# A change to a kernel

A Trainium2 kernel in Tile. Each change is traced through the code before it is run; then its result is given, and at the end why.

## The inputs

From the reference program:

~~~python
D_MODEL = 1024
BATCH = 1
SEQ = 256
DEPTH = 2
CTX_LEN = 256
GRID_W = 64
F32 = jnp.float32
NORM_EPS = 1e-6
N_BRANCH = 4
BRANCH_W = D_MODEL // N_BRANCH
A_HD = 64
A_HEADS = BRANCH_W // A_HD
A_W = A_HEADS * A_HD
A_DECAY_R = 32
A_AAA_R = 32
A_GATE_R = 64
A_GN_EPS = 64e-5
A_COLS = (A_W, A_W, A_W, A_DECAY_R, A_DECAY_R, A_AAA_R, A_AAA_R, A_GATE_R)
A_IN = sum(A_COLS)
B_DK = 64
B_DV = 64
B_HEADS = BRANCH_W // B_DV
B_QK = B_HEADS * B_DK
B_VW = B_HEADS * B_DV
B_CONV = 7
B_CHUNK = 64
B_COLS = (B_QK, B_QK, B_VW, B_HEADS, B_HEADS, B_HEADS, B_HEADS, B_VW)
B_IN = sum(B_COLS)
C_DV = 64
C_HEADS = BRANCH_W // C_DV
C_DK = C_DV // 2
C_QK = C_HEADS * C_DK
C_VW = C_HEADS * C_DV
C_GATE_R = 16
C_GATE_NORM = 16.0
C_CHUNK = 64
C_COLS = (C_QK, C_QK, C_VW, C_GATE_R, C_GATE_R, C_VW)
C_IN = sum(C_COLS)
D_HD = 64
D_HEADS = BRANCH_W // D_HD
D_KV_HEADS = 2
WINDOW = 128
BLOCK = 128
ROPE_BASE = 10000.0
D_COLS = (D_HEADS * D_HD, D_KV_HEADS * D_HD, D_KV_HEADS * D_HD)
~~~

The reference program's inputs, by name, type and shape:

~~~text
x: float32 [1, 256, 1024]
c: float32 [1, 1024]
ctx: float32 [1, 256, 1024]
c_ctx: float32 [1024]
ada_w: float32 [2, 1024, 6144]
ada_b: float32 [2, 6144]
norm_g: float32 [2, 4, 1024]
w_in: float32 [2, 1024, 7408]
gate_b: float32 [2, 4, 1024]
w_branch: float32 [2, 4, 256, 1024]
w_out: float32 [2, 1024, 1024]
rwkv_mu: float32 [2, 960]
rwkv_w0: float32 [2, 2, 256]
rwkv_w2: float32 [2, 2, 32, 256]
rwkv_a0: float32 [2, 2, 256]
rwkv_a2: float32 [2, 2, 32, 256]
rwkv_g2: float32 [2, 64, 256]
rwkv_kk: float32 [2, 256]
rwkv_ka: float32 [2, 256]
rwkv_rk: float32 [2, 4, 64]
rwkv_ln_g: float32 [2, 256]
rwkv_ln_b: float32 [2, 256]
gdn_conv: float32 [2, 7, 768]
gdn_a_log: float32 [2, 2, 4]
gdn_dt_bias: float32 [2, 2, 4]
gdn_norm_g: float32 [2, 64]
gla_gw2: float32 [2, 2, 16, 128]
gla_gb: float32 [2, 2, 128]
gla_norm_g: float32 [2, 64]
attn_sink: float32 [2, 4]
ffn_w1: float32 [2, 1024, 5632]
ffn_w2: float32 [2, 2816, 1024]
~~~

## The kernel

This version passes the check below. Parts that the changes do not touch are left out, as marked.

~~~python
import numpy as np
from contextlib import ExitStack, contextmanager
import concourse.bass as bass
import concourse.tile as tile
from concourse import mybir
F32 = mybir.dt.float32
F32R = mybir.dt.float32r
ACTF = mybir.ActivationFunctionType
ALU = mybir.AluOpType
AX = mybir.AxisListType
MARKS = None
PSUM = bass.MemoryType.PSUM
DRAM = bass.MemoryType.DRAM
D = 1024
WB = {"m": (2, 1, 1), "f": (2, 2, 2), "s": (6, 2, 0)}
T = 512
KD = 8
DEPTH = 2
FH = 2816
# ... lines 20 to 24 left out
R_CONV, R_NG0, R_NG2, R_GB, R_GLAB, R_GDNG, R_GLAG, R_DT, R_AL = 26, 68, 76, 84, 116, 118, 119, 120, 121
# ... lines 26 to 95 left out
def bc(ap, shape, axis):
    return ap.unsqueeze(axis).to_broadcast(shape)
class Kern:
    def __init__(self, tc, A, out, dbg=None):
        self.tc, self.nc, self.A, self.out, self.dbgd = tc, tc.nc, A, out, dbg or {}
        self.es = ExitStack()
        self.uid = 0
        self.last = None
    def nm(self, s="t"):
        self.uid += 1
        return f"{s}_{self.uid}"
# ... lines 107 to 109 left out
    def pool(self, name, bufs=1, space=None, es=None, side=None):
        kw = {} if space is None else {"space": space}
        if side:
            kw["side"] = side
        if space is None or space == PSUM:
            kw["reuse_waits"] = "tile"
        return (es or self.es).enter_context(self.tc.tile_pool(name=self.nm(name), bufs=bufs, **kw))
# ... lines 117 to 133 left out
    def act(self, out, in_, func, bias=0.0, scale=1.0, acc=None):
        kw = {} if acc is None else {"accum_out": acc}
        return self.nc.scalar.activation(out=out, in_=in_, func=func, bias=bias, scale=scale, **kw)
    def sig(self, out, in_, nbias=0.0, scale=1.0, shift=0.0):
        self.act(out, in_, ACTF.Exp, scale=-scale, bias=nbias)
        self.act(out, out, ACTF.Ln, bias=1.0)
        self.act(out, out, ACTF.Exp, scale=-1.0, bias=shift)
    def cp(self, out, in_, scale=1.0):
        return self.nc.scalar.activation(out=out, in_=in_, func=ACTF.Copy, scale=scale)
    def tt(self, out, a, b, op=ALU.mult, eng=None):
        return (eng or self.nc.vector).tensor_tensor(out=out, in0=a, in1=b, op=op)
    def ts(self, out, a, s1, s2=None, op0=ALU.mult, op1=None, eng=None):
        kw = {} if op1 is None else {"op1": op1}
        return (eng or self.nc.vector).tensor_scalar(out=out, in0=a, scalar1=s1, scalar2=s2, op0=op0, **kw)
    def stt(self, out, a, s, b, op0=ALU.mult, op1=ALU.mult):
        return self.nc.vector.scalar_tensor_tensor(out=out, in0=a, scalar=s, in1=b, op0=op0, op1=op1)
    def mm(self, out, lhsT, rhs, start=True, stop=True, skip=False):
        self.last = self.nc.tensor.matmul(out, lhsT=lhsT, rhs=rhs, start=start, stop=stop, skip_group_check=skip)
    def mmT(self, out, in_, idn):
# ... lines 153 to 162 stand in the diff
        for k in ("idn", "ones"):
            self.const(k, self.cst)
        self.zero = self.cst.tile([128, 128], F32R, name="zero")
        nc.gpsimd.memset(self.zero.bitcast(F32), 0.0)
        self.wp = self.pool("wp", 3)
        self.dram = self.pool("dram", 1, DRAM)
# ... lines 169 to 174 left out
    def load_params(self, l, pool, tmp):
# ... lines 176 to 179 left out
        def rows(r, src, n):
            dm(out=PR[r:r + n, :], in_=src.rearrange("(r p) -> r p", p=128))
# ... lines 182 to 202 left out
        P = pool.tile([128, 128], F32, name=self.nm("P"))
        nc.vector.tensor_copy(P, pt[:, 0:128])
        Q = pool.tile([128, 64], F32, name=self.nm("Q"))
# ... lines 206 to 210 left out
        self.P, self.Q = P, Q
    def shift_mix(self, ps, mi, out, q0, tmp, rows=128):
# ... lines 213 to 216 left out
        src = ps[0:rows, 0:n * 256].rearrange("p (s t) -> p s t", t=256)
# ... lines 218 to 224 left out
        self.act(out, in_, ACTF.Ln, bias=self.eps(eps, out), scale=scale)
        self.act(out, out, ACTF.Exp, scale=-0.5)
# ... lines 227 to 240 left out
    def tri_inverse(self, st, TT, tmp, step=lambda n=1: None):
# ... lines 242 to 294 left out
        for d in range(2):
            for p in range(2):
                r = p * 64 + 32 * d
                for b in range(2):
                    o = TT(d, b)[r:r + 32, :, q_of(1 - d)]
                    src = pw[r:r + 32, b * 8:b * 8 + 8, :]
# ... lines 301 to 304 left out
    def rwkv(self, l, getp, misc, y, full, other=lambda: None):
        nc, P, Q = self.nc, self.P, self.Q
        q0 = 0 if full else 256
        qs = 0 if full else 4
        c3 = lambda z: z.rearrange("p (n i) -> p n i", i=64)
        fl = lambda z: z.rearrange("p n i -> p (n i)")
        rws = [slice(0, 64), slice(64, 128)]
        with ExitStack() as es:
            main = self.pool("rw", 1, es=es)
            AR = main.tile([128, 2, 2, 8, 2, 64], F32, name=self.nm("AR"))
            XR = main.tile([128, 2, 2, 2, 8, 64], F32, name=self.nm("XR"))
# ... lines 316 to 337 left out
            for b in range(2):
# ... lines 339 to 356 left out
                for d in range(2):
# ... lines 358 to 372 left out
                    lo, hi = slice(0, 64), slice(1, 65)
# ... lines 374 to 388 left out
                    pr = c3(self.ps())
                    for p in range(2):
                        rw, ro = rws[p], rws[1 - p]
                        stn = lambda n: BK[rw, n, p:p + 2, :].rearrange("p m i -> p (m i)")
                        XL = tmp.tile([128, 8, 64], F32, tag="XL", name=self.nm("XL"), bufs=2)
                        for hf in range(2):
# ... lines 395 to 397 left out
                            for n4 in range(4):
                                n = hf * 4 + n4
                                self.mm(pp[:, n4, 0:mc], stn(n), AR[rw, d, b, n, 0:mc])
                            self.tt(XL[:, h4], pp[:, :, 0], bc(rmask[:, d, 0], [128, 4, 64], 1))
                            if mc == 2:
                                self.tt(XR[:, d, b, p, h4], pp[:, :, 1], bc(rmask[:, d, 1], [128, 4, 64], 1))
                        self.tri_put(st, d, b, p, XL[rw])
                        for n in range(8):
                            self.mm(pr[rw, n], XL[ro, n], Vo[ro, b, n])
                        pt = c3(self.ps())
                        for n in range(8):
                            self.mmT(pt[:, n], stn(n), self.c["idn"][rw, rw])
                        self.cp(BKt[:, d, b, p], pt)
                    self.cp(R0[:, d, b], pr)
                qq = slice(q0, T)
                self.tt(kds[0][:, qq], kds[0][:, qq], kds[1][:, qq], ALU.add, eng=nc.gpsimd)
                self.stt(kds[0][:, qq], kds[0][:, qq], P[:, R_RK + b:R_RK + b + 1], r[:, qq])
# ... lines 415 to 419 left out
            step = self.side(og)
            e2 = ExitStack()
            t2 = self.pool("rwi", 1, es=e2)
            self.mark("rtri%d" % l)
            self.tri_inverse(st, lambda d, b: TT[:, d, b], t2, step)
# ... lines 425 to 434 stand in the diff
                for d in range(2):
                    with HP():
                        n = ORD[d][s]
                        UV = ch.tile([128, 2, 2, 64], F32, tag=f"UV{d}", name=self.nm("UV"))
                        for p in range(2):
                            nc.gpsimd.tensor_copy(UV[rws[1 - p], :, p], Vo[rws[1 - p], :, n])
# ... lines 441 to 453 stand in the diff
                        nc.vector.tensor_copy(UV[0:64, :, 0], pu[0:64])
# ... lines 455 to 461 stand in the diff
                            ei = n if d == 0 else (7 if n == 0 else n - 1)
                            Zn = ch.tile([128, 2, 64], F32, tag=f"Z{d}", name=self.nm("Z"))
                            for b in range(2):
                                if s == 0:
                                    self.ts(Zn[:, b], pz[:, b], E[:, d, b, ei:ei + 1])
                                else:
                                    self.stt(Zn[:, b], pz[:, b], E[:, d, b, ei:ei + 1], ZE[d][:, b], ALU.mult, ALU.add)
                            Z[d] = Zn
                            if s < 6:
                                n2 = ORD[d][s + 1]
                                e2i = n2 if d == 0 else (7 if n2 == 0 else n2 - 1)
# ... lines 473 to 488 stand in the diff
            sg = o1.tile([64, 512], F32, name=self.nm("sg"))
# ... lines 490 to 497 stand in the diff
                self.act(sq[:, sl], pd[:, sl], ACTF.Square)
                pq = self.ps()
                self.mm(pq[:, sl], self.c["ones"], sq[:, sl])
                self.rsq(sq[:, sl], pq[:, sl], 1.0 / 64, GN_EPS)
                self.tt(ysb[:, sl], pd[:, sl], sq[:, sl])
                self.ts(ysb[:, sl], ysb[:, sl], P[:, R_LNG + b:R_LNG + b + 1], P[:, R_LNB + b:R_LNB + b + 1], ALU.mult, ALU.add)
                self.tt(ysb[:, sl], ysb[:, sl], bon[:, b, sl], ALU.add, eng=nc.gpsimd)
                pg = self.ps()
                self.mm(pg[:, sl], g2[:, 128 * b:128 * b + 128], sg[:, sl])
                self.tt(ysb[:, sl], pg[:, sl], ysb[:, sl])
                nc.sync.dma_start(out=y[:, b], in_=ysb[:, sl])
            e3.close()
            step(1000)
    def gdn(self, l, getp, misc, sg, y, full, other=lambda: None):
        nc, P, Q = self.nc, self.P, self.Q
        q0 = 0 if full else 256
        qs = 0 if full else 4
        with ExitStack() as es:
            main = self.pool("gd", 1, es=es)
# ... lines 517 to 528 left out
            qi = main.tile([128, 2, 2, 512], F32, name=self.nm("qi"))
            el = main.tile([128, 2, 2, 8], F32, name=self.nm("el"))
            st = self.tri_begin()
            At = main.tile([128, 2, 2, 8, 64], F32, name=self.nm("At"))
            TK = main.tile([128, 8, 8], F32, name=self.nm("TK"))
# ... lines 534 to 558 left out
            pc = self.ps()[:, 0:64].rearrange("p (m n c) -> p m n c", m=4, c=2)
# ... lines 560 to 567 left out
            def conv(nme, blk, out, qq):
# ... lines 569 to 573 left out
                src = ps[:, 0:n * 256].rearrange("p (s t) -> p s t", t=256)
# ... lines 575 to 583 left out
            def norm(b, w, qq):
                z = QK[:, b, w, qq:T]
                sq = tmp.tile([128, 512], F32, tag="sq", name=self.nm("sq"))
# ... lines 587 to 604 left out
            for b in range(2):
                for src, dst, sc in ((v2[:, b], Vt[:, b], 1.0), (QK[:, b, 0], kt[:, b], 1.0)):
                    pv = self.ps().rearrange("p (n e) -> p n e", e=64)
                    for n in range(8):
                        for p in range(2):
                            rw = slice(64 * p, 64 * p + 64)
                            self.mm(pv[rw, n], src[rw, 64 * n:64 * n + 64], self.c["idn"][rw, rw])
                    self.cp(dst, pv, scale=sc)
            for b in range(2):
                Dm = []
                for d in range(2):
                    pb = self.ps().rearrange("p (n i) -> p n i", i=64)
                    for n in range(8):
                        for p in range(2):
                            rw = slice(64 * p, 64 * p + 64)
# ... lines 620 to 633 left out
                for hf in range(2):
                    pr = self.ps().rearrange("p (n m i) -> p n m i", m=2, i=64)
                    mc = 2 if (full or hf) else 1
                    for n4 in range(4):
                        n = 4 * hf + n4
                        for p in range(2):
                            rw = slice(64 * p, 64 * p + 64)
                            tk = slice(64 * n, 64 * n + 64)
                            self.mm(pr[rw, n4, 0:mc], QK[rw, b, 0, tk], QK[rw, b, 0:mc, tk])
                    for d in range(2):
                        for n4 in range(4):
                            n = 4 * hf + n4
                            self.stt(Sm[:, d, n], pr[:, n4, 0], nB[:, n, 2 * d + b:2 * d + b + 1], Dm[d][:, n])
                        if mc == 2:
                            self.tt(At[:, d, b, 4 * hf:4 * hf + 4], pr[:, :, 1], Dm[d][:, 4 * hf:4 * hf + 4])
# ... lines 649 to 655 left out
            t2 = self.pool("gdi", 1, es=e2)
            self.mark("gtri%d" % l)
            TT = main.tile([128, 2, 2, 8, 64], F32, name=self.nm("TT"))
            nc.gpsimd.memset(TT.rearrange("p d b n i -> p (d b n i)"), 0.0)
            self.tri_inverse(st, lambda d, b: TT[:, d, b], t2, lambda: step(2))
            e2.close()
# ... lines 662 to 670 stand in the diff
                for d in range(2):
                    with HP():
                        n = ORD[d][s]
                        tk = slice(64 * n, 64 * n + 64)
                        So = St[d]
                        rws = [slice(0, 64), slice(64, 128)]
# ... lines 677 to 696 stand in the diff
                            Sn = ch.tile([128, 2, 64], F32, tag=f"S{d}", name=self.nm("S"))
                            for b in range(2):
                                if s == 0:
                                    nc.vector.tensor_copy(Sn[:, b], pz[:, b])
                                else:
# ... lines 702 to 733 stand in the diff
        qs = 0 if full else 4
# ... lines 735 to 741 stand in the diff
            nc.gpsimd.memset(gw[64:96], 0.0)
            for d in range(2):
                nc.sync.dma_start(out=gw[64 + 16 * d:80 + 16 * d, 128 * d:128 * d + 128], in_=self.A["gla_gw2"][l, d])
            qf = main.tile([128, 2, 512], F32, name=self.nm("qf"))
            kf = main.tile([128, 2, 512], F32, name=self.nm("kf"))
            kft = main.tile([128, 2, 4, 128], F32, name=self.nm("kft"))
            E = main.tile([128, 2, 8], F32, name=self.nm("E"))
            AS = main.tile([128, 4, 4, 128], F32, name=self.nm("AS"))
            fl = lambda z: z.rearrange("p n i -> p (n i)")
            c3 = lambda z: z.rearrange("p (n i) -> p n i", i=64)
            for d in range(2):
                pz = self.ps()
                self.mm(pz, gw[64:96, 128 * d:128 * d + 128], misc[64:96])
                gb = P[:, R_GLAB + d:R_GLAB + d + 1]
                e = tmp.tile([128, 512], F32, tag="e", name=self.nm("e"))
                mn = tmp.tile([128, 512], F32, tag="mn", name=self.nm("mn"))
                self.act(e, pz, ACTF.Abs, bias=gb)
                self.ts(mn, pz, gb, 0.0, ALU.add, ALU.min)
                self.act(e, e, ACTF.Exp, scale=-1.0)
                self.act(e, e, ACTF.Ln, bias=1.0)
                D1 = tmp.tile([128, 8, 65], F32, tag="D1", name=self.nm("D1"))
                self.tt(D1[:, :, 1:65], c3(mn), c3(e), ALU.subtract)
                mid = 32 if d == 0 else 30
                nc.vector.tensor_reduce(out=D1[:, :, 0], in_=D1[:, :, 1:mid + 2], axis=AX.X, op=ALU.add, negate=True)
                Fc = tmp.tile([128, 8, 65], F32, tag="Fc", name=self.nm("Fc"))
                nc.vector.tensor_tensor_scan(out=fl(Fc), data0=smask, data1=fl(D1), initial=0.0, op0=ALU.mult, op1=ALU.add)
# ... lines 768 to 770 left out
                self.act(fl(EN), fl(Fc), ACTF.Exp, scale=-1.0 / 16)
                G = tmp.tile([128, 8], F32, tag="G", name=self.nm("G"))
                self.tt(G[:, 0:7], Fc[:, 0:7, 64], Fc[:, 1:8, 0], ALU.subtract)
                self.tt(G[:, 7:8], Fc[:, 7, 64:65], Fc[:, 0, 0:1], ALU.subtract)
                self.act(E[:, d], G, ACTF.Exp, scale=1.0 / 16)
                lo, hi = slice(0, 64), slice(1, 65)
                EI, EK = ((EP[:, :, hi], EN[:, :, hi]), (EN[:, :, lo], EP[:, :, lo]))[d]
                self.stt(c3(qf[:, d])[:, qs:8], c3(q)[:, qs:8], float(32 ** -0.5), EI[:, qs:8])
                self.tt(c3(kf[:, d]), c3(k), EK)
                pt = self.ps()
                for t4 in range(4):
                    self.mmT(pt[:, 128 * t4:128 * t4 + 128], kf[:, d, 128 * t4:128 * t4 + 128], self.c["idn"])
                self.cp(kft[:, d].rearrange("p t c -> p (t c)"), pt)
                yield
            t0 = q0 // 128
            for h in range(4):
                hw = slice(32 * h, 32 * h + 32)
                for d in range(2):
                    pa = self.ps().rearrange("p (t i) -> p t i", i=128)
                    for t4 in range(t0, 4):
                        tk = slice(128 * t4, 128 * t4 + 128)
                        self.mm(pa[:, t4], kf[hw, d, tk], qf[hw, d, tk])
                    m = bc(lmask[:, d], [128, 4 - t0, 128], 1)
                    if d == 0:
                        self.tt(AS[:, h, t0:4], pa[:, t0:4], m)
                    else:
                        a2 = tmp.tile([128, 4, 128], F32, tag="a2", name=self.nm("a2"))
# ... lines 798 to 812 stand in the diff
                    n = ORD[d][s]
                    Zo = Z[d]
                    cr = slice(64 * (n % 2), 64 * (n % 2) + 64)
                    if s < 7:
                        pz = self.ps("Z")
                        for h in range(4):
                            self.mm(pz[32 * h:32 * h + 32, 0:64], kft[cr, d, n // 2, 32 * h:32 * h + 32],
                                    vt[cr, n // 2, 64 * h:64 * h + 64])
                        ei = n if d == 0 else (7 if n == 0 else n - 1)
                        Zn = tmp.tile([128, 64], F32, tag=f"Z{d}", name=self.nm("Z"), bufs=3)
                        if s == 0:
                            self.ts(Zn, pz[:, 0:64], E[:, d, ei:ei + 1])
                        else:
                            self.stt(Zn, pz[:, 0:64], E[:, d, ei:ei + 1], ZE[d], ALU.mult, ALU.add)
                        Z[d] = Zn
                        if s < 6:
                            n2 = ORD[d][s + 1]
                            e2i = n2 if d == 0 else (7 if n2 == 0 else n2 - 1)
# ... lines 831 to 845 stand in the diff
        with ExitStack() as es:
            main = self.pool("at", 1, es=es)
            tmp = self.pool("att", 2, es=es)
            qx, k, vt = yield from load(main, tmp)
            perm = self.const("perm", main)
            cos, sin = self.const("cos", main), self.const("sin", main)
            amask = self.const("amask", main).rearrange("p (d i) -> p d i", d=2)
            sink = main.tile([128, 4], F32, name=self.nm("sink"))
            nc.sync.dma_start(out=sink, in_=self.A["attn_sink"][l].partition_broadcast(128))
            lat = slice(256, 512)
            yy = main.tile([128, 2, 512], F32, name=self.nm("yy"))
            for z in (k[:, lat], qx[:, 0, lat], qx[:, 1, lat]):
                pr = self.ps()
                self.mm(pr[:, 0:256], perm, z)
                t1 = tmp.tile([128, 256], F32, tag="t1", name=self.nm("t1"))
                self.tt(t1, pr[:, 0:256], sin)
                self.tt(z, z, cos, eng=nc.gpsimd)
                self.tt(z, z, t1, ALU.add, eng=nc.gpsimd)
            yield
            sc = 64 ** -0.5
            units = [(h, t4, 256 if t4 < 2 else 512) for t4 in range(0 if full else 2, 4) for h in range(4)]
            for h, t4, nk in units:
                g, a = h // 2, h % 2
                rw = slice(64 * g, 64 * g + 64)
                pS = self.ps("S")
                self.mm(pS[:, 0:nk], qx[rw, a, 128 * t4:128 * t4 + 128], k[rw, 0:nk], stop=(nk == 256), skip=True)
                if nk == 512:
                    o = 384 if t4 == 2 else 256
                    self.mm(pS[:, o:o + 128], self.c["idn"], amask[:, t4 - 2], start=False, stop=True, skip=True)
                m = tmp.tile([128, 6], F32, tag="m", name=self.nm("m"))
                nc.vector.tensor_reduce(out=m[:, 0:1], in_=pS[:, 0:nk], axis=AX.X, op=ALU.max)
                self.ts(m[:, 1:2], m[:, 0:1], sc, sink[:, h:h + 1], ALU.mult, ALU.max)
                self.ts(m[:, 2:3], m[:, 1:2], -1.0)
                Pm = tmp.tile([128, 512], F32, tag="P", name=self.nm("P"))
                self.act(Pm[:, 0:nk], pS[:, 0:nk], ACTF.Exp, bias=m[:, 2:3], scale=sc, acc=m[:, 3:4])
                self.act(m[:, 4:5], sink[:, h:h + 1], ACTF.Exp, bias=m[:, 2:3])
                self.tt(m[:, 3:4], m[:, 3:4], m[:, 4:5], ALU.add)
                nc.vector.reciprocal(m[:, 5:6], m[:, 3:4])
                self.ts(Pm[:, 0:nk], Pm[:, 0:nk], m[:, 5:6])
# ... lines 885 to 888 left out
                self.cp(PT[:, 0:nk], pT[:, 0:nk])
                if h == 0:
                    po = self.ps("O")
                orw = slice(64 * a, 64 * a + 64)
                for j in range(nk // 128):
                    self.mm(po[orw, 128 * g:128 * g + 128], vt[:, j, 64 * g:64 * g + 64], PT[:, 128 * j:128 * j + 128],
                            start=(j == 0), stop=(j == nk // 128 - 1))
                if h == 3:
                    nc.vector.tensor_copy(yy[:, :, 128 * t4:128 * t4 + 128], po[:, 0:256].rearrange("p (g c) -> p g c", g=2))
                yield
# ... lines 899 to 908 stand in the diff
        return [wp.tile([128, 1024], F32R, tag=g + f, name=self.nm(g), bufs=WB[f][1]) for g in ("whi", "wlo")]
    def wraw(self, pieces, f):
        wp = self.wps if f == "s" else self.wp
        raw = wp.tile([128, 1024], F32, tag="raw" + f, name=self.nm("raw"), bufs=WB[f][0])
        for dst, src in pieces:
            self.nc.sync.dma_start(out=dst(raw), in_=src)
# ... lines 915 to 928 stand in the diff
        for k in range(KD):
            self.mm(pd[:, 0:n], h3[:, k], hh[:, k, ts], start=(k == 0), stop=False)
            self.mm(pd[:, 0:n], h3[:, k], hl[:, k, ts], start=False, stop=False)
            self.mm(pd[:, 0:n], l3[:, k], hh[:, k, ts], start=False, stop=(k == KD - 1))
        return pd
    def dense_t(self, w, nk, c0, n, hh, hl, tiles, per, fs="m"):
        pds = {t: self.ps("t") for t in tiles}
        for kp in range(nk // per):
            f = fs[kp % len(fs)]
            src = w[kp * per * 128:(kp + 1) * per * 128, c0:c0 + n] if isinstance(c0, int) else None
            v = lambda z: z[:, 0:per * n].rearrange("p (k c) -> p k c", c=n)
            if src is not None:
                pieces = [(v, src.rearrange("(k p) c -> p k c", p=128))]
            else:
                pieces, o = [], 0
                for a, m in c0:
                    s = w[kp * per * 128:(kp + 1) * per * 128, a:a + m].rearrange("(k p) c -> p k c", p=128)
                    pieces.append((lambda z, o=o, m=m: v(z)[:, :, o:o + m], s))
                    o += m
            raw = self.wraw(pieces, f)
            hi, lo = self.wparts(f)
            self.split(hi[:, 0:per * n], lo[:, 0:per * n], raw[:, 0:per * n])
            for kk in range(per):
                k = kp * per + kk
                for t in tiles:
                    tk = slice(128 * t, 128 * t + 128)
                    a, z = k == 0, k == nk - 1
                    self.mm(pds[t][:, 0:n], hh[:, k, tk], v(hi)[:, kk], start=a, stop=False)
                    self.mm(pds[t][:, 0:n], hh[:, k, tk], v(lo)[:, kk], start=False, stop=False)
                    self.mm(pds[t][:, 0:n], hl[:, k, tk], v(hi)[:, kk], start=False, stop=z)
        return pds
    def cond(self):
        nc = self.nc
        with ExitStack() as es:
# ... lines 963 to 966 left out
            pc = self.ps()
            self.mmT(pc[:, 0:16], C, self.c["idn"][0:16, 0:16])
            th = t.tile([128, 16], F32, name="th")
            self.sig(th, pc[:, 0:16])
            self.tt(th, th, pc[:, 0:16])
# ... lines 972 to 974 left out
            t3 = th.rearrange("p (v k) -> p v k", v=2)
            self.cp(v[:, :, :, 0], t3)
            self.tt(v[:, :, :, 1], t3, v[:, :, :, 0].bitcast(F32), ALU.subtract)
    def ada_row(self, l, g, pool, f):
        pm = self.psf("f")
# ... lines 980 to 986 stand in the diff
                self.mm(pm, self.c4[:, k], v(lo)[:, kk], start=False, stop=(k == KD - 1))
        t = pool.tile([128, 512], F32, tag="g", name=self.nm("g"))
        self.nc.vector.tensor_copy(t[0:4], pm[0:4])
        return t
    def ada_f(self, l, j0, mod, pool, f="f"):
        for g in range(4):
# ... lines 993 to 997 left out
            self.nc.vector.tensor_reduce(out=m, in_=pt.rearrange("p b (v w) -> p b v w", w=2), axis=AX.X, op=ALU.add)
            self.tt(m, m, bc(self.adab[:, j0 * 8 + 4 * g:j0 * 8 + 4 * g + 4], [128, 4, 2], 2), ALU.add)
# ... lines 1000 to 1010 left out
    def modcols(self, mod, ng, pool):
        Ac = pool.tile([128, 8, 2], F32, name=self.nm("Ac"))
        self.ts(Ac, mod[:, 8:16], 1.0, op0=ALU.add)
# ... lines 1014 to 1040 left out
    def gtiles(self, l, g, row, ngi, tiles, pool):
# ... lines 1042 to 1044 left out
        rw = pool.tile([5, 1024], F32, name=self.nm("rw"))
        self.nc.sync.dma_start(out=rw, in_=row[g])
        G = {}
        for v in ((0, 1) if tiles[0] < 2 else (0,)):
            G[v] = pool.tile([128, 1024], F32, name=self.nm("G"))
            for h in range(2):
                hs = slice(512 * h, 512 * h + 512)
                pg = self.psf("f")
# ... lines 1053 to 1055 left out
    def residual(self, l, w, nk, hh, hl, tiles, per, g, row, ngi, xt, side="left"):
        nc = self.nc
        with ExitStack() as es:
# ... lines 1059 to 1063 left out
            for h in range(2):
                pds = self.dense_t(w, nk, 512 * h, 512, hh, hl, tiles, per, "mf")
                for t in tiles:
                    junk = p2.tile([128, 512], F32, tag="jk", name=self.nm("jk"))
                    self.act(junk, pds[t], ACTF.Square, acc=ss[t][:, h:h + 1])
                    nc.vector.tensor_copy(yr[t][:, 512 * h:512 * h + 512], pds[t])
            for t in tiles:
                self.tt(ss[t][:, 0:1], ss[t][:, 0:1], ss[t][:, 1:2], ALU.add)
                self.rsq(ss[t][:, 0:1], ss[t][:, 0:1], 1.0 / D, EPS)
                self.stt(yr[t], yr[t], ss[t][:, 0:1], G[0 if t >= 2 else 1])
                self.tt(xt[:, t], xt[:, t], yr[t], ALU.add, eng=nc.gpsimd)
    def layer(self, l, xs, full, nxt):
        nc, A = self.nc, self.A
        w_in = A["w_in"][l]
        q0 = 0 if full else 256
        tiles = [0, 1, 2, 3] if full else [2, 3]
        qts, ats = slice(q0, T), slice(0, T)
        P, Q = self.P, self.Q
# ... lines 1082 to 1085 left out
        gd = self.dram.tile([8, 128, 4, T - q0], F32, name=self.nm("gd"))
        ym = ExitStack()
        yd = self.dram.tile([4, 128, 2, T - q0], F32, name=self.nm("yd"))
        gtp = self.pool("gt", 2, es=ym)
        hs = ExitStack()
        hp = self.pool("h1", 1, es=hs)
        hh = hp.tile([128, KD, 512], F32R, name=self.nm("hh"))
# ... lines 1093 to 1100 stand in the diff
                return col(768)
            c0, ts = off[n[:-1]]
            return col(c0 + 128 * int(n[-1]), ts)
        def silu2(c0, dst, tmp):
            for b in range(2):
                pg = col(c0 + 128 * b, qts)
                t = tmp.tile([128, 512], F32, tag="gt", name=self.nm("gt"), bufs=2)
                n = T - q0
                self.sig(t[:, 0:n], pg[:, 0:n])
                self.tt(dst[:, b, qts], t[:, 0:n], pg[:, 0:n])
# ... lines 1111 to 1113 left out
        pm = self.dense_f([self.kcols(w_in, 896, 64), self.kcols(w_in, 2512, 32, 64), self.kcols(w_in, 1728, 32, 96)], hh, hl, ats)
        with ExitStack() as e:
            self.shift_mix(pm, 7, misc, 0, self.pool("ms", 1, es=e), rows=64)
        self.cp(misc[64:128], pm[64:128])
        n = T - q0
        def load_attn(p, tmp):
            aq = p.tile([128, 2, 512], F32, name=self.nm("aq"))
            ak = p.tile([128, 512], F32, name=self.nm("ak"))
            vt = p.tile([128, 4, 128], F32, name=self.nm("vt"))
            self.cp(ak, col(3056))
            yield
            for a in range(2):
                pq = self.dense_f([self.kcols(w_in, 2800 + 64 * a, 64), self.kcols(w_in, 2928 + 64 * a, 64, 64)], hh, hl, qts)
                self.cp(aq[:, a, qts], pq[:, 0:n])
                yield
            vf = tmp.tile([128, 512], F32, tag="P", name=self.nm("vf"))
            self.cp(vf, col(3184))
            pv = self.ps()
            for t in range(4):
                self.mmT(pv[:, 128 * t:128 * t + 128], vf[:, 128 * t:128 * t + 128], self.c["idn"])
            self.cp(vt.rearrange("p t c -> p (t c)"), pv)
# ... lines 1135 to 1147 stand in the diff
                self.cp(vt[:, t], pv[t][:, 0:256])
# ... lines 1149 to 1155 stand in the diff
        with ExitStack() as e:
            p = self.pool("gin", 1, es=e)
            sg = p.tile([128, 2, 512], F32, name=self.nm("sg"))
            silu2(1744, sg, p)
            self.gdn(l, getp, misc, sg, yd[1], full, lambda: self.gla(l, load_gla, misc, yd[2], full))
        self.mark("gates%d" % l)
        mx.close()
# ... lines 1163 to 1169 stand in the diff
                nc.sync.dma_start(out=gd[fb, :, i], in_=t[:, 0:n])
        self.mark("ada%d" % l)
        row = self.dram.tile([2, 5, 1024], F32, name=self.nm("row"))
        for g in range(2):
            nc.sync.dma_start(out=row[g, 4], in_=A["ada_b"][l, 2048 + 3072 * g:3072 + 3072 * g])
            self.ada_r(l, 2 + 3 * g, row[g], gtp)
# ... lines 1176 to 1189 left out
        with ExitStack() as e:
# ... lines 1191 to 1194 left out
            for i in range(4):
                y = p.tile([128, 2, T - q0], F32, tag="y", name=self.nm("y"))
# ... lines 1197 to 1200 left out
            for fb in range(8):
# ... lines 1202 to 1204 left out
                src = [(lambda z, i=i: v(z)[:, i], A["w_branch"][l, i, :, 128 * fb:128 * fb + 128].rearrange("(k p) c -> p k c", p=128))
                       for i in range(4)]
                hi, lo = self.wload(src, "mf"[fb % 2])
# ... lines 1208 to 1230 left out
        with ExitStack() as e:
            p = self.pool("h2", 1, es=e)
            hh = p.tile([128, KD, 512], F32R, name=self.nm("hh"))
            hl = p.tile([128, KD, 512], F32R, name=self.nm("hl"))
# ... lines 1235 to 1238 left out
            for j in range(22):
                pg = self.dense_f([self.kcols(w1, 128 * j, 128)], hh, hl, qts, "f")
# ... lines 1241 to 1243 left out
                pu = self.dense_f([self.kcols(w1, FH + 128 * j, 128)], hh, hl, qts, "mf"[j % 2])
# ... lines 1245 to 1259 left out
    def xload(self, l, es, tiles):
        xt = self.pool("x", 1, es=es, side="right").tile([128, 4, 1024], F32, name=self.nm("xt"))
        for t in tiles:
            if l == 0:
                src = (self.A["ctx"] if t < 2 else self.A["x"])[0, 128 * (t % 2):128 * (t % 2) + 128]
            else:
                src = self.xsave[t - 2]
# ... lines 1267 to 1309 left out
def kernel(**inputs):
# ... lines 1311 to 1316 left out
    for n, a in feeds.items():
        arrays[f"in_{n}_dram"] = a
        A[n] = nc.dram_tensor(f"in_{n}_dram", a.shape, mybir.dt.from_np(a.dtype), kind="ExternalInput").ap()
# ... lines 1320 to 1324 left out
~~~

## The check

Each version is built for the chip and then run in the instruction-level simulator with its race detector on. The run must end, and the outputs must be finite and agree with the reference within bounds. A version can fail by a data race, a semaphore race, a deadlock, NaN or inf, wrong values, a read of memory that it has not written, or a refusal by the build. The simulator fills memory that was never written with NaN and refuses most reads of bytes that still belong to an earlier tile. Tile gives a tile its slot at its first write; tiles of one tag take their slots in the order in which the code first writes them, while other ready work may be reordered; a deadlock over slots is found when the kernel is built. The race detector takes semaphore waits and drains, with what follows from them, as order. Queue order serves between TensorE's matmuls and transposes, except in the row-tile case below; on another engine it does not order a compute instruction's write after an earlier compute instruction's read, whatever the distance. It also counts as data races, when nothing orders them, two engines on one PSUM bank and 32-partition quadrant, reads included; two matmuls from different row tiles of one tiling mode into one bank and quadrant; and two Pool instructions in which different Q7 cores both read or both write the same 16 partitions, the cores being counted from each operand's start partition. A wait on an engine's compute instruction covers its earlier compute instructions. Most reads of SBUF or PSUM bytes last written under another tensor's name are refused, padding included.

## Change 1, to the kernel above

~~~diff
--- before.py
+++ after.py
@@ -153,10 +153,19 @@
         return self.nc.tensor.transpose(out, in_, idn)
     def ps(self, name="m"):
         return self.psm.tile([128, 512], F32, tag="m", name=self.nm(name))
+    def pc(self, i):
+        return self.psc[:, i].rearrange("p (b e) -> p b e", b=2)
+    def gather_out(self, Y, po, n, seen):
+        if n in seen:
+            self.tt(Y[:, :, n], Y[:, :, n], po, ALU.add)
+        else:
+            self.nc.vector.tensor_copy(Y[:, :, n], po)
+        seen.add(n)
     def setup(self):
         nc = self.nc
         self.psd = self.pool("psd", 1, PSUM)
-        self.psm = self.pool("psm", 5, PSUM)
+        self.psm = self.pool("psm", 4, PSUM)
+        self.psc = self.pool("psc", 1, PSUM).tile([128, 2, 128], F32, name="psc")
         self.cst = self.pool("cst")
         nc.scalar.preload_act_table_set("natural_log_exp_and_others")
         self.c = {}
@@ -425,10 +434,9 @@
             e2.close()
             self.mark("rchain%d" % l)
             e3 = ExitStack()
-            ch = self.pool("rwc", 3, es=e3)
-            Yp = [self.ps("Y") for _ in range(2)]
-            for b in range(2):
-                self.mm(Yp[b].rearrange("p (a c) -> p a c", a=4), self.zero, bc(self.zero, [128, 4, 128], 1), start=True, stop=False, skip=True)
+            ch = self.pool("rwc", 2, es=e3)
+            Y = ch.tile([128, 2, 8, 64], F32, name=self.nm("Y"), bufs=1)
+            seen = set()
             Z, ZE = [None, None], [None, None]
             HP = lambda: self.tc.high_priority(offset=20000)
             for s in range(8):
@@ -441,13 +449,13 @@
                         if s == 0:
                             R = R0[:, d, :, n, :]
                         else:
-                            pr = self.ps("R")[:, 0:128].rearrange("p (b e) -> p b e", b=2)
+                            pr = self.pc(d)
                             for b in range(2):
                                 for rw in rws:
                                     self.mm(pr[rw, b], AR[rw, d, b, n, 0], Z[d][rw, b])
                             R = ch.tile([128, 2, 64], F32, tag=f"R{d}", name=self.nm("R"))
                             self.tt(R, pr, R0[:, d, :, n, :], ALU.add)
-                        pu = self.ps("U")[:, 0:128].rearrange("p (b e) -> p b e", b=2)
+                        pu = self.pc(d)
                         for b in range(2):
                             for rw in rws:
                                 self.mm(pu[rw, b], TT[rw, d, b, n], R[rw, b])
@@ -455,7 +463,7 @@
                         self.cp(UV[64:128, :, 1], pu[64:128])
                         Zo = Z[d]
                         if s < 7:
-                            pz = self.ps("Z")[:, 0:128].rearrange("p (b e) -> p b e", b=2)
+                            pz = self.pc(d)
                             for b in range(2):
                                 for p in range(2):
                                     self.mm(pz[rws[p], b], BKt[:, d, b, p, n], UV[:, b, p])
@@ -473,16 +481,18 @@
                                 ZE[d] = ch.tile([128, 2, 64], F32, tag=f"ZE{d}", name=self.nm("ZE"))
                                 self.tt(ZE[d], Zn, bc(E[:, d, :, e2i], [128, 2, 64], 2), eng=nc.gpsimd)
                     if n >= qs:
+                        po = self.ps("Y")[:, 0:128].rearrange("p (b e) -> p b e", b=2)
                         for b in range(2):
                             for p in range(2):
-                                o = Yp[b][rws[p], 64 * n:64 * n + 64]
-                                self.mm(o, UV[:, b, p], XR[:, d, b, p, n], start=False, stop=False, skip=True)
+                                o = po[rws[p], b]
+                                self.mm(o, UV[:, b, p], XR[:, d, b, p, n], stop=(s == 0), skip=True)
                                 if s:
-                                    self.mm(o, Zo[rws[p], b], AR[rws[p], d, b, n, 1], start=False, stop=False, skip=True)
+                                    self.mm(o, Zo[rws[p], b], AR[rws[p], d, b, n, 1], start=False, skip=True)
+                        self.gather_out(Y, po, n, seen)
                     step()
             self.mark("rout%d" % l)
             o1 = self.pool("rw3", 1, es=e3)
-            o = self.pool("rwo", 1, es=e3)
+            o = self.pool("rwo", 2, es=e3)
             g2 = o1.tile([64, 256], F32, name=self.nm("g2"))
             nc.sync.dma_start(out=g2, in_=self.A["rwkv_g2"][l])
             cent = self.const("cent", o1)
@@ -490,8 +500,7 @@
             sl = slice(q0, T)
             self.sig(sg[:, sl], misc[0:64, sl])
             for b in range(2):
-                ysb = o.tile([128, 512], F32, tag="ysb", name=self.nm("ysb"))
-                self.cp(ysb[:, sl], Yp[b][:, sl])
+                ysb = Y[:, b].rearrange("p n e -> p (n e)")
                 pd = self.ps()
                 self.mm(pd[:, sl], cent, ysb[:, sl])
                 sq = o.tile([128, 512], F32, tag="sq", name=self.nm("sq"))
@@ -662,9 +671,8 @@
             self.mark("gchain%d" % l)
             e3 = ExitStack()
             ch = self.pool("gdc", 2, es=e3)
-            Yp = [self.ps("Y") for _ in range(2)]
-            for b in range(2):
-                self.mm(Yp[b].rearrange("p (a c) -> p a c", a=4), self.zero, bc(self.zero, [128, 4, 128], 1), start=True, stop=False, skip=True)
+            Y = ch.tile([128, 2, 8, 64], F32, name=self.nm("Y"), bufs=1)
+            seen = set()
             St = [None, None]
             HP = lambda: self.tc.high_priority(offset=20000)
             for s in range(8):
@@ -677,20 +685,24 @@
                         if s == 0:
                             R = Vt[:, :, n, :]
                         else:
-                            pr = self.ps("R")[:, 0:128].rearrange("p (b e) -> p b e", b=2)
+                            pr = self.pc(d)
                             for b in range(2):
                                 for rw in rws:
                                     self.mm(pr[rw, b], ke[rw, d, b, tk], So[rw, b])
                             R = ch.tile([128, 2, 64], F32, tag=f"R{d}", name=self.nm("R"))
                             self.tt(R, Vt[:, :, n, :], pr, ALU.subtract)
-                        pu = self.ps("U")[:, 0:128].rearrange("p (b e) -> p b e", b=2)
+                        pu = self.pc(d)
                         for b in range(2):
                             for rw in rws:
                                 self.mm(pu[rw, b], TT[rw, d, b, n], R[rw, b])
                         if s < 7:
                             U2 = ch.tile([128, 2, 64], F32, tag=f"U2{d}", name=self.nm("U2"))
                             self.tt(U2, pu, bc(Wk[:, d, n], [128, 2, 64], 2))
-                            pz = self.ps("S")[:, 0:128].rearrange("p (b e) -> p b e", b=2)
+                        if n >= qs:
+                            U = ch.tile([128, 2, 64], F32, tag=f"U{d}", name=self.nm("U"))
+                            self.tt(U, pu, bc(TK[:, n, 2 * d:2 * d + 2], [128, 2, 64], 2))
+                        if s < 7:
+                            pz = self.pc(d)
                             for b in range(2):
                                 for rw in rws:
                                     self.mm(pz[rw, b], kt[rw, b, n], U2[rw, b])
@@ -702,32 +714,31 @@
                                     self.stt(Sn[:, b], So[:, b], el[:, d, b, n:n + 1], pz[:, b], ALU.mult, ALU.add)
                             St[d] = Sn
                     if n >= qs:
-                        U = ch.tile([128, 2, 64], F32, tag=f"U{d}", name=self.nm("U"))
-                        self.tt(U, pu, bc(TK[:, n, 2 * d:2 * d + 2], [128, 2, 64], 2))
+                        po = self.ps("Y")[:, 0:128].rearrange("p (b e) -> p b e", b=2)
                         for b in range(2):
                             for rw in rws:
-                                o = Yp[b][rw, tk]
+                                o = po[rw, b]
                                 if s:
-                                    self.mm(o, So[rw, b], qi[rw, d, b, tk], start=False, stop=False, skip=True)
-                                self.mm(o, U[rw, b], At[rw, d, b, n], start=False, stop=False, skip=True)
+                                    self.mm(o, So[rw, b], qi[rw, d, b, tk], stop=False, skip=True)
+                                self.mm(o, U[rw, b], At[rw, d, b, n], start=(s == 0), skip=True)
+                        self.gather_out(Y, po, n, seen)
                     step(2)
             self.mark("gout%d" % l)
             o = self.pool("gdo", 1, es=e3)
             for b in range(2):
-                self.rms_gate(Yp[b], y[:, b], sg[:, b], P[:, R_GDNG:R_GDNG + 1], q0, o)
+                self.rms_gate(Y[:, b].rearrange("p n e -> p (n e)"), y[:, b], sg[:, b], P[:, R_GDNG:R_GDNG + 1], q0, o, "sq")
             e3.close()
             step(1000)
-    def rms_gate(self, Yp, y, sg, g, q0, o, tags=("sq", "t")):
+    def rms_gate(self, Y, y, sg, g, q0, o, tag):
         sl = slice(q0, T)
-        sq = o.tile([128, 512], F32, tag=tags[0], name=self.nm("sq"))
-        self.act(sq[:, sl], Yp[:, sl], ACTF.Square)
+        sq = o.tile([128, 512], F32, tag=tag, name=self.nm("sq"))
+        self.act(sq[:, sl], Y[:, sl], ACTF.Square)
         pq = self.ps()
         self.mm(pq[:, sl], self.c["ones"], sq[:, sl])
         self.rsq(sq[:, sl], pq[:, sl], 1.0 / 64, EPS)
-        t = o.tile([128, 512], F32, tag=tags[1], name=self.nm("t"))
-        self.tt(t[:, sl], Yp[:, sl], sq[:, sl])
-        self.stt(t[:, sl], t[:, sl], g, sg[:, sl])
-        self.nc.sync.dma_start(out=y, in_=t[:, sl])
+        self.tt(sq[:, sl], Y[:, sl], sq[:, sl])
+        self.stt(Y[:, sl], sq[:, sl], g, sg[:, sl])
+        self.nc.sync.dma_start(out=y, in_=Y[:, sl])
     def gla(self, l, load, misc, y, full):
         nc, P, Q = self.nc, self.P, self.Q
         q0 = 0 if full else 256
@@ -735,7 +746,8 @@
         with ExitStack() as es:
             main = self.pool("gl", 1, es=es)
             tmp = self.pool("glt", 1, es=es)
-            q, k, vt, sg = yield from load(main, tmp)
+            qk, vt, sg = yield from load(main, tmp)
+            q, k = qk[:, 0], qk[:, 1]
             lmask = self.const("lmask", main).rearrange("p (d i) -> p d i", d=2)
             smask = self.const("smask", main)
             gw = main.tile([128, 256], F32, name=self.nm("gw"))
@@ -798,15 +810,15 @@
                         self.tt(a2[:, t0:4], pa[:, t0:4], m)
                         self.tt(AS[:, h, t0:4], AS[:, h, t0:4], a2[:, t0:4], ALU.add, eng=nc.gpsimd)
                     yield
-            Yp = [self.ps("Y") for _ in range(2)]
-            for b in range(2):
-                self.mm(Yp[b].rearrange("p (a c) -> p a c", a=4), self.zero, bc(self.zero, [128, 4, 128], 1), start=True, stop=False, skip=True)
-            for h in range(4):
-                b, p = h // 2, h % 2
+            Y = qk
+            for b in range(2):
+                py = self.ps()
                 for t4 in range(t0, 4):
                     tk = slice(128 * t4, 128 * t4 + 128)
-                    self.mm(Yp[b][64 * p:64 * p + 64, tk], vt[:, t4, 64 * h:64 * h + 64], AS[:, h, t4],
-                            start=False, stop=False, skip=True)
+                    for p in range(2):
+                        h = 2 * b + p
+                        self.mm(py[64 * p:64 * p + 64, tk], vt[:, t4, 64 * h:64 * h + 64], AS[:, h, t4])
+                self.cp(Y[:, b, q0:T], py[:, q0:T])
             Z, ZE = [None, None], [None, None]
             for s in range(8):
                 for d in range(2):
@@ -831,15 +843,17 @@
                             ZE[d] = tmp.tile([128, 64], F32, tag=f"ZE{d}", name=self.nm("ZE"), bufs=2)
                             self.ts(ZE[d], Zn, E[:, d, e2i:e2i + 1], eng=nc.gpsimd)
                     if s and n >= qs:
-                        for h in range(4):
-                            b, p = h // 2, h % 2
-                            hw = slice(32 * h, 32 * h + 32)
-                            self.mm(Yp[b][64 * p:64 * p + 64, 64 * n:64 * n + 64], Zo[hw], qf[hw, d, 64 * n:64 * n + 64],
-                                    start=False, stop=False, skip=True)
+                        for b in range(2):
+                            po = self.ps("o")[:, 0:64]
+                            for p in range(2):
+                                hw = slice(64 * b + 32 * p, 64 * b + 32 * p + 32)
+                                self.mm(po[64 * p:64 * p + 64], Zo[hw], qf[hw, d, 64 * n:64 * n + 64])
+                            o = Y[:, b, 64 * n:64 * n + 64]
+                            self.tt(o, o, po, ALU.add)
                     yield
             for b in range(2):
                 yield
-                self.rms_gate(Yp[b], y[:, b], sg[:, b], P[:, R_GLAG:R_GLAG + 1], q0, tmp, ("e", "mn"))
+                self.rms_gate(Y[:, b], y[:, b], sg[:, b], P[:, R_GLAG:R_GLAG + 1], q0, tmp, ("e", "mn")[b])
             yield "hold"
     def attn(self, l, load, y, full):
         nc = self.nc
@@ -899,10 +913,10 @@
             q0 = 0 if full else 256
             nc.sync.dma_start(out=y, in_=yy[:, :, q0:T])
             yield "hold"
-    def wload(self, pieces, f):
+    def wload(self, pieces, f, eng=None):
         raw = self.wraw(pieces, f)
         hi, lo = self.wparts(f)
-        self.split(hi, lo, raw)
+        self.split(hi, lo, raw, eng)
         return hi, lo
     def wparts(self, f):
         wp = self.wps if f == "s" else self.wp
@@ -915,14 +929,14 @@
         return raw
     def psf(self, f):
         return self.psd.tile([128, 512], F32, tag="d" + f, name=self.nm("pd"), bufs=WB[f][2])
-    def split(self, hi, lo, x):
+    def split(self, hi, lo, x, eng=None):
         self.cp(hi, x)
-        self.tt(lo, x, hi.bitcast(F32), ALU.subtract)
+        self.tt(lo, x, hi.bitcast(F32), ALU.subtract, eng=eng)
     def kcols(self, w, c0, n, o=0):
         return (lambda raw: raw.rearrange("p (k c) -> p k c", c=128)[:, :, o:o + n],
                 w[:, c0:c0 + n].rearrange("(k p) c -> p k c", p=128))
-    def dense_f(self, pieces, hh, hl, ts, f="m"):
-        hi, lo = self.wload(pieces, f)
+    def dense_f(self, pieces, hh, hl, ts, f="m", eng=None):
+        hi, lo = self.wload(pieces, f, eng)
         n = ts.stop - ts.start
         pd = self.psf(f)
         h3, l3 = (z.rearrange("p (k c) -> p k c", c=128) for z in (hi, lo))
@@ -980,7 +994,7 @@
         v = lambda z: z.rearrange("p (k c) -> p k c", c=512)
         for kp in range(4):
             src = self.A["ada_w"][l][kp * 256:kp * 256 + 256, 512 * g:512 * g + 512].rearrange("(k p) c -> p k c", p=128)
-            hi, lo = self.wload([(v, src)], f)
+            hi, lo = self.wload([(v, src)], f, self.nc.gpsimd if f == "f" else None)
             for kk in range(2):
                 k = kp * 2 + kk
                 self.mm(pm, self.c4[:, k], v(hi)[:, kk], start=(k == 0), stop=False)
@@ -1093,8 +1107,8 @@
         hl = hp.tile([128, KD, 512], F32R, name=self.nm("hl"))
         self.norm_h(xs[1], [0, 1, 2, 3], Ac, Bc, hh, hl)
         xs[0].close()
-        def col(c0, ts=ats, f="m"):
-            return self.dense_f([self.kcols(w_in, c0, 128)], hh, hl, ts, f)
+        def col(c0, ts=ats, f="m", eng=None):
+            return self.dense_f([self.kcols(w_in, c0, 128)], hh, hl, ts, f, eng)
         off = {"r": (0, qts), "k": (256, ats), "v": (512, ats), "gq": (960, qts), "gk": (1216, ats), "gv": (1472, ats)}
         def getp(n):
             if n == "W":
@@ -1135,13 +1149,12 @@
             yield
             return aq, ak, vt
         def load_gla(p, tmp):
-            lq = p.tile([128, 512], F32, name=self.nm("lq"))
-            lk = p.tile([128, 512], F32, name=self.nm("lk"))
+            qk = p.tile([128, 2, 512], F32, name=self.nm("lqk"))
             vt = p.tile([128, 4, 256], F32, name=self.nm("vt"))
             sg = p.tile([128, 2, 512], F32, name=self.nm("sg"))
-            self.cp(lk, col(2128))
+            self.cp(qk[:, 1], col(2128))
             yield
-            self.cp(lq[:, qts], col(2000, qts)[:, 0:n])
+            self.cp(qk[:, 0, qts], col(2000, qts)[:, 0:n])
             yield
             pv = self.dense_t(w_in, KD, 2256, 256, hh, hl, [0, 1, 2, 3], 4)
             for t in range(4):
@@ -1149,7 +1162,7 @@
             yield
             silu2(2544, sg, tmp)
             yield
-            return lq, lk, vt, sg
+            return qk, vt, sg
         self.mark("rwkv%d" % l)
         self.rwkv(l, getp, misc, yd[0], full, lambda: self.attn(l, load_attn, yd[3], full))
         self.mark("gdn%d" % l)
@@ -1163,7 +1176,7 @@
         n = T - q0
         for fb in range(8):
             for i in range(4):
-                pg = col(3312 + 1024 * i + 128 * fb, qts, "f")
+                pg = col(3312 + 1024 * i + 128 * fb, qts, "f", nc.gpsimd)
                 t = gtp.tile([128, 512], F32, tag="g", name=self.nm("g"))
                 j = 32 + i * 8 + fb
                 self.sig(t[:, 0:n], pg[:, 0:n], Q[:, j:j + 1])
~~~

### Trace

**Step 1. Hunks in order.**
- Helpers: `pc(i)` is a [128,2,64] view of a fixed PSUM tile; `gather_out` sums into SBUF `Y`.
- Setup: `psm` goes 5→4 and a one-buffer pool `psc` holds [128,2,128] F32.
- rwkv chain: `rwc` 3→2 buffers, `Y` replaces `Yp`, and pr/pu/pz use `pc(d)`. Output goes through `po` and `gather_out`.
- rwkv out: `rwo` 1→2, `ysb` becomes a view of `Y`.
- gdn chain: the same, with `U` moved before pz.
- `rms_gate`: one scratch tag, result written in place into `Y`.
- gla: `qk` replaces q and k and is reused as `Y`; `py` and `po` are added.
- `wload`, `split`, `dense_f`, `ada_row`, `col`: optional engine, Pool for the gates and the "f" ada rows.
- `load_gla` returns `qk, vt, sg`.

**Step 2. PSUM total.** `psd` takes tags dm with 1, df with 2, ds with 0: 3 banks. `psm` takes 4. `psc` is 2·128·4 = 1024 B, padded to 1 bank. The sum is 8 banks of 8, the same as 3+5 before.

**Step 3. Do pr, pu and pz overwrite each other too early in rwkv?** At s=1, d=0: pr fills `psc[:,0]`, and `self.tt(R, pr, R0...)` reads it. The pu matmuls need R, so they come after that read. `UV[0:64,:,0]` (VectorE) and `UV[64:128,:,1]` (ScalarE) read pu; pz takes `UV[:, b, p]`, both p values, so it follows both reads. `Zn` reads pz, and pr at s=2 needs Z[0]. s=0 skips pr and s=7 skips pz. The data chain orders every reuse.

**Step 4. Same question in gdn.** pu is read by `U2` and, for n >= qs, by `U`. pz needs U2 but not U, so the pz write over U's source is a plain write after read. `self.tt(U, pu, ...)` is now traced before `pz = self.pc(d)`, on the same tile and bytes, so a semaphore is generated for it. Had U stayed below, it would have read pz; the move avoids that. At s=7 U2 is absent and U still exists when n >= qs.

**Step 5. d=0 and d=1 share a bank.** Could a matmul into `psc[:,1]` meet a VectorE read of `psc[:,0]` in one quadrant? The PSUM page of the Trainium skill makes that an error. Both halves belong to one tensor, and same-bank accesses of two engines within a tensor are serialized. The ScalarE read of d=0 against a VectorE read of d=1 falls under that rule too. The start flag of d=1 clears has_written bits in the bank, yet every pc matmul is a single start-and-stop write. No later add depends on the bits.

**Step 6. Row tiles in that bank.** pr and pu have operands at `rw` and output at `rw`: row tile 0 to quadrants 0–1, row tile 64 to quadrants 2–3, for both d. The gdn pz does the same. The rwkv pz has K=128, a different tiling mode from the K=64 ones, so it is not a pair of row tiles of one mode.

**Step 7. Accumulation in `po`.** rwkv, s=1, b=0, p=0: UV·XR with start true and stop false, then Zo·AR with start false. Then p=1 uses other quadrants. b=1, p=0 starts again and clears the bits of quadrants 0–1, after the b=0 group has ended in program order. In gdn the first matmul So·qi is ready early and U·At is late. Might b=1's start move between them, so that b=0's add becomes an overwrite? All of them write one bank of one tile, and two TensorE instructions there keep queue order, so the start of b=1 stays behind b=0's add. At s=0 gdn has `start=(s == 0)` true with only U·At, and rwkv has `stop=(s == 0)`. Flags are right at both ends.

**Step 8. `gather_out`.** Each d visits each n once, so the first visitor copies and the second adds. po is [128,2,64] and `Y[:, :, n]` is [128,2,64]. Without `full`, n runs 4..7 and readers take columns 256:512, exactly the written blocks. One PSUM input per VectorE instruction is legal.

**Step 9. Two buffers in rwc.** At s=3, Zn takes the slot of Z(s=1), last read as Zo at s=2 by po and pr. Zo, from s=2, holds the other slot. UV(s) reuses UV(s−2), whose po matmuls do not depend on UV(s). No ring forms. The bytes per partition fall from 3·5120 = 15360 to 10240+4096 = 14336. `rwo` held ysb and sq, 4096; now it holds two sq, 4096.

**Step 10. gdn space.** `gdc` grows from 8192 to 12288; with `gdo` the end phase goes from 12288 to 14336. Growth is small and the total cannot be formed from the printed lines.

**Step 11. Four `psm` slots.** dense_t over four tiles keeps four accumulators open at once and needs all four. Its loop has no yield inside, and the previous holders must only be able to finish. attn holds `O` over four heads while pS and pT pass: 3 slots at most, plus a transient Y. rwkv preparation holds pr with two pp and a pt: 4 or fewer, and pp frees as soon as it is read. In gdn the chain no longer holds `Yp`, and Y's reader needs no other psm tile. The tri_inverse body, where load_gla's dense_t may run, is left out; a tile there would have to need a later psm tile to block it. Nothing printed shows that.

**Step 12. gla reuse of q and k.** q and k are read by `self.stt(c3(qf...` and `self.tt(c3(kf...`, both before `Y = qk`. Tracked write after read covers the copy. `py` gets columns 128·t0 to 511, and `self.cp(Y[:, b, q0:T], ...)` reads just those. For h=2b+p, rows 32h = 64b+32p match `hw`. The two matmuls in `po` go to different quadrants, so their different row tiles (0 and 32, or 64 and 96) do not meet. s=0 adds nothing because the state is zero.

**Step 13. `rms_gate`.** sq holds the squares, then rsqrt, then Y·sq; the stt writes Y, and the DMA reads Y. No later reader wants the old Y. In rwkv, pd is computed from ysb before `self.tt(ysb[:, sl], pd...)` overwrites it. Tags e and mn have 512 fp32, which fits.

**Step 14. Pool subtraction.** raw, hi and lo are all in SBUF, start at partition 0 and span 128, so each Q7 core keeps its own 16 partitions. lo is still written under F32R. Nothing touches PSUM, which GpSimd may not access. Semaphores link Pool to the matmuls.

**Step 15. Weighing.** No fault was found. What remains is the reduced psm depth against unseen tri_inverse lines, then gdn space. The riskiest new access is pz overwriting pu in `psc`, closed by `self.tt(U, pu, ...)` standing before `pz = self.pc(d)`. The forecast is that the version passes.

Verdict before the run: it passes the check (chance of passing: 79 in 100).

### Result

The version passed the check.

## Why change 1 passed

A near version failed with a data race:

~~~text
PsumBankConflict: PSUM bank conflict (core 0): PE WRITE(psc_64) and the earlier PE WRITE(psc_64) both use PSUM bank 7, partitions 0-31, and nothing orders them: the earlier instruction is PE instruction #2848 and engine PE is only synchronized with PE instructions through #2846. PSUM collision: two Tensor Engine matmuls from different row tiles (stationary operands at SBUF partitions 0 and 64, tiling mode 32x64) write the same PSUM bank quadrant (partitions 0-63 and 0-63) without ordering. The PE array runs different row tiles of one tiling mode concurrently; on trn2 this is NRT error 1004 (PSUM_COLLISION) at 4 or more fp32 columns per matmul and silently wrong sums at 1-2 columns.
[cut]
~~~

From that version to this one (the hunks that bear on the fault; 7 others are left out):

~~~diff
--- before.py
+++ after.py
@@ -166,5 +166,5 @@
         self.psd = self.pool("psd", 1, PSUM)
         self.psm = self.pool("psm", 4, PSUM)
-        self.psc = self.pool("psc", 1, PSUM).tile([128, 4, 128], F32, name="psc")
+        self.psc = self.pool("psc", 1, PSUM).tile([128, 2, 128], F32, name="psc")
         self.cst = self.pool("cst")
         nc.scalar.preload_act_table_set("natural_log_exp_and_others")
@@ -699,4 +699,8 @@
                             U2 = ch.tile([128, 2, 64], F32, tag=f"U2{d}", name=self.nm("U2"))
                             self.tt(U2, pu, bc(Wk[:, d, n], [128, 2, 64], 2))
+                        if n >= qs:
+                            U = ch.tile([128, 2, 64], F32, tag=f"U{d}", name=self.nm("U"))
+                            self.tt(U, pu, bc(TK[:, n, 2 * d:2 * d + 2], [128, 2, 64], 2))
+                        if s < 7:
                             pz = self.pc(d)
                             for b in range(2):
@@ -711,7 +715,5 @@
                             St[d] = Sn
                     if n >= qs:
-                        U = ch.tile([128, 2, 64], F32, tag=f"U{d}", name=self.nm("U"))
-                        self.tt(U, pu, bc(TK[:, n, 2 * d:2 * d + 2], [128, 2, 64], 2))
-                        po = self.pc(2)
+                        po = self.ps("Y")[:, 0:128].rearrange("p (b e) -> p b e", b=2)
                         for b in range(2):
                             for rw in rws:
@@ -842,11 +844,11 @@
                             self.ts(ZE[d], Zn, E[:, d, e2i:e2i + 1], eng=nc.gpsimd)
                     if s and n >= qs:
-                        po = self.pc(3)
-                        for h in range(4):
-                            b, p = h // 2, h % 2
-                            hw = slice(32 * h, 32 * h + 32)
-                            self.mm(po[64 * p:64 * p + 64, b], Zo[hw], qf[hw, d, 64 * n:64 * n + 64])
-                        o = Y[:, :, 64 * n:64 * n + 64]
-                        self.tt(o, o, po, ALU.add)
+                        for b in range(2):
+                            po = self.ps("o")[:, 0:64]
+                            for p in range(2):
+                                hw = slice(64 * b + 32 * p, 64 * b + 32 * p + 32)
+                                self.mm(po[64 * p:64 * p + 64], Zo[hw], qf[hw, d, 64 * n:64 * n + 64])
+                            o = Y[:, b, 64 * n:64 * n + 64]
+                            self.tt(o, o, po, ALU.add)
                     yield
             for b in range(2):
~~~

The easiest place to break is the gla output product. `Zo[hw]` has 32 rows and gives 64 output partitions, so p=0 uses row tile 0 for b=0 and row tile 64 for b=1, and both write partitions 0-63. The near version put all four products in `po = self.pc(3)`, part of a [128, 4, 128] F32 tile that fills one bank.

Its message gives row tiles 0 and 64, mode 32x64 and partitions 0-63 for both, and says PE is synchronized only through #2846 while the earlier write is #2848. The pair is likely h=0 and h=2. The message does not name the code lines.

The deciding rule, from the message and the PSUM page, is that row tiles of one mode may not write one bank and quadrant unordered; queue order does not serve there.

Here `po = self.ps("o")[:, 0:64]` stands inside `for b in range(2)`. Each b gets its own `psm` tile, and two live tiles never share a bank; a reused slot waits for its release. Inside one `po`, row tiles 0 and 32, or 64 and 96, write partitions 0-63 and 64-127, which are different quadrants.

The 64-row chain products left in `psc` pair each row tile with its own quadrants.

On a chip. No chip run of this version is shown, and a pass in the simulator leaves that open.

The trace in hindsight. Step 12 decided it: the two matmuls in one `po` go to different quadrants. It left unsaid that the pair 0 and 64, the one in the message, is parted by a tile for each b. The recount agrees: 8 PSUM banks; 15360 B to 14336 B in rwkv; 12288 B to 14336 B at the gdn end.

Step 15 ranked pz over pu first. In the near version `U` did read `pu` after `pz = self.pc(d)` was written for s < 7, which would likely give wrong values; the passing version has the read before.

Steps 10 and 11 left gdn space and psm depth open on left-out lines. The pass settles both for this build.

To carry over. When small matmul outputs are moved into a shared PSUM tile, list for each product the row tile from the operands' start partition and the quadrants from the output, and check that no two row tiles of one mode meet in a bank and quadrant without a wait.
